# A change to a kernel

A Trainium2 kernel in Tile for eight cores. Each change is traced through the code before it is run; then its result is given, and at the end why.

## The inputs

From the reference program:

~~~python
D_MODEL = 1024
BATCH = 1
SEQ = 1024
DEPTH = 2
GRID_W = 64
CTX_LEN = 256
N_MIXERS = 2
HEAD_DIM = 64
NORM_EPS = 1e-6
ATTN_SCALE = HEAD_DIM ** -0.5
A_HEADS = 16
A_KV_HEADS = 4
A_GROUP = A_HEADS // A_KV_HEADS
A_WIDTH = A_HEADS * HEAD_DIM
A_KV_WIDTH = A_KV_HEADS * HEAD_DIM
A_IN = 2 * A_WIDTH + 2 * A_KV_WIDTH
ROPE_THETA = 10000.0
ROPE_AXIS_DIM = HEAD_DIM // 2
ROPE_HALF = ROPE_AXIS_DIM // 2
Q_BLOCK = 128
B_HEADS = 16
B_WIDTH = B_HEADS * HEAD_DIM
B_IN = 4 * B_WIDTH
WIN_R = 8
WIN_C = 16
N_A_LAYERS = (DEPTH + N_MIXERS - 1) // N_MIXERS
N_B_LAYERS = DEPTH // N_MIXERS
kernel_name = "hybrid_gqa_natten_prefix_dit"
_drawn_inputs = setup_float32
def setup_float32(seed: int = 0) -> dict:
    key = jax.random.key(0)
    ks = jax.random.split(key, 20)
    f32 = jnp.float32
    d = D_MODEL
    nrm = lambda k, shp, s: (jax.random.normal(k, shp, f32) * s)
    return {
        "x": nrm(ks[0], (BATCH, SEQ, d), 1.0),
        "c": nrm(ks[1], (BATCH, d), 1.0),
        "ctx": nrm(ks[2], (BATCH, CTX_LEN, d), 1.0),
        "c_ctx": nrm(ks[3], (d,), 1.0),
        "norm_g": 1.0 + nrm(ks[4], (DEPTH, d), 0.02),
        "w_mod": nrm(ks[5], (DEPTH, d, 3 * d), 0.5 * d ** -0.5),
        "b_mod": nrm(ks[6], (DEPTH, 3 * d), 0.01),
        "a_w_in": nrm(ks[7], (N_A_LAYERS, d, A_IN), d ** -0.5),
        "a_q_norm_g": 1.0 + nrm(ks[8], (N_A_LAYERS, HEAD_DIM), 0.02),
        "a_k_norm_g": 1.0 + nrm(ks[9], (N_A_LAYERS, HEAD_DIM), 0.02),
        "a_w_out": nrm(ks[10], (N_A_LAYERS, A_WIDTH, d), A_WIDTH ** -0.5),
        "b_w_in": nrm(ks[11], (N_B_LAYERS, d, B_IN), d ** -0.5),
        "b_rpb": nrm(ks[12], (N_B_LAYERS, B_HEADS, 2 * WIN_R - 1, 2 * WIN_C - 1), 0.02),
        "b_w_out": nrm(ks[13], (N_B_LAYERS, B_WIDTH, d), B_WIDTH ** -0.5),
        "final_norm_g": 1.0 + nrm(ks[14], (d,), 0.02),
    }
def setup_float32(seed=0):
    import zlib
    import numpy as np
    out = dict(_drawn_inputs(seed))
    spreads = {}
    factors = {'ctx': 3.171,
     'norm_g': 8.0,
     'b_mod': 8.0,
     'a_q_norm_g': 8.0,
     'a_k_norm_g': 8.0,
     'b_rpb': 59.029,
     'final_norm_g': 8.337}
    for name, (base, spread) in spreads.items():
        noise = np.random.default_rng([zlib.crc32(name.encode()), seed]).standard_normal(out[name].shape)
        drawn = base * np.exp(spread * noise) if base else spread * noise
        out[name] = __import__('jax').numpy.asarray(drawn.astype(out[name].dtype))
    for name, factor in factors.items():
        out[name] = (out[name] * factor).astype(out[name].dtype)
    return out
def setup_inputs():
    return {k: jnp.asarray(v).astype(jnp.bfloat16) for k, v in setup_float32(0).items()}
~~~

## The kernel

This version passes the check below. Parts that the changes do not touch are left out, as marked.

~~~python
import numpy as np
import ml_dtypes
from concourse import bass, mybir
F32 = mybir.dt.float32
F32R = mybir.dt.float32r
F16 = mybir.dt.float16
BF = mybir.dt.bfloat16
ACT = mybir.ActivationFunctionType
ALU = mybir.AluOpType
AX = mybir.AxisListType
G8 = [list(range(8))]
NEG = -30000.0
# ... lines 13 to 21 left out
def _tables():
    p = np.arange(128)
    d = p % 64
    axis, half, i = d // 32, (d % 32) // 16, d % 16
# ... lines 26 to 41 left out
    ms = np.where(ok, 0.0, NEG)
    mt = ms.T
    ch = np.zeros((128, 832), np.float32)
# ... lines 45 to 56 left out
    cb = np.zeros((128, 192), np.float32)
# ... lines 58 to 66 left out
def kernel(tc, ins, outs):
    nc = tc.nc
    out = outs[0]
    V, S, P, T = nc.vector, nc.scalar, nc.gpsimd, nc.tensor
# ... lines 71 to 76 left out
    with tc.sbuf_pool(name="w", bufs=1) as wp, tc.sbuf_pool(name="k", bufs=1) as kp, \
            tc.sbuf_pool(name="t", bufs=2) as tp, \
            tc.psum_pool(name="pa", bufs=2) as pa, tc.psum_pool(name="pb", bufs=4) as pb:
        def bank(shape, dt=F32, name="bk"):
            return pb.tile(shape, dt, name=name, tag="bk")
        def big(shape, dt=F32, name="bg"):
            return pa.tile(shape, dt, name=name, tag="bg")
        S.preload_act_table_set("natural_log_exp_and_others")
        dma = nc.sync.dma_start
        def after(d, ref):
            tc.add_manual_dep(d.ins, ref.ins.name, mybir.DependencyInfo(
# ... lines 88 to 92 left out
        cb = kp.tile([128, 192], BF, name="cb")
        cf = kp.tile([128, 256], F32, name="cf")
        ch = kp.tile([128, 832], F16, name="ch")
        tab = kp.tile([128, 2, 160], F32, name="tab")
        wm = [wp.tile([128, 8, 384], BF, name="wm0", tag="wm")]
        wa = wp.tile([128, 8, 2560], BF, name="wa", tag="wa")
        wao = wp.tile([128, 8, 1024], BF, name="wao", tag="wao")
        gfb = wp.tile([128, 1024], BF, name="gfb")
        rp = kp.tile([30, 31], BF, name="rp")
# ... lines 102 to 104 left out
        wbv = ins["b_w_in"][0].rearrange("(k p) c -> p k c", p=128)
        dma(out=cb[:], in_=cb_d[:, :])
        dma(out=vec[0:8, :], in_=ins["c"][0].rearrange("(a b) -> a b", b=128))
        dma(out=vec[8:16, :], in_=ins["c_ctx"][:].rearrange("(a b) -> a b", b=128))
        dma(out=cin, in_=ins["ctx"][0])
        dma(out=xin, in_=ins["x"][0])
        dma(out=wm[0][:], in_=wmv[0])
        dma(out=vec2[0:16, :], in_=ins["norm_g"][:, :].rearrange("l (a b) -> (l a) b", b=128))
        dma(out=vec2[16:22, :], in_=ins["b_mod"][:, :].rearrange("l (a b) -> (l a) b", b=128))
        for u, nm in enumerate(("a_q_norm_g", "a_k_norm_g")):
            dma(out=vec2[22 + u:23 + u, :].rearrange("o (v d) -> o v d", v=2),
                in_=ins[nm][:, :].unsqueeze(1).broadcast_to([1, 2, 64]))
        dma(out=rp[:], in_=ins["b_rpb"][0].rearrange("h a b -> (h a) b"))
        dma(out=ch[:], in_=ch_d[:, :])
        dma(out=cf[:], in_=cf_d[:, :])
        dma(out=wa[:, :, 1024:1280], in_=wav[:, :, 1024:1280])
        idb, idf, idh = cb[:, 0:128], cf[:, 0:128], ch[:, 0:128]
        ones64 = ch[:, 128:192]
        onr = kp.tile([128, 128], F32R, name="onr")
        blr = kp.tile([128, 128], F32R, name="blr")
        one_f = tp.tile([128, 128], F32, name="one_f", tag="lnv")
# ... lines 126 to 132 left out
        vps = bank([128, 16], BF, "vps")
# ... lines 134 to 138 left out
        S.activation(sc[:, 1], sc[:, 0], ACT.Exp, scale=-1.0)
        S.activation(sc[:, 2], sc[:, 1], ACT.Ln, bias=1.0)
        S.activation(sc[:, 1], sc[:, 2], ACT.Exp, scale=-1.0)
# ... lines 142 to 146 left out
        def matvec(l):
            ps = bank([128, 3, 4], name="mps")
# ... lines 149 to 153 left out
        def modloc(l, ps):
# ... lines 155 to 158 left out
            V.tensor_add(loc[:], loc[:],
                         vt[:, 16 + 3 * l:19 + 3 * l].unsqueeze(2).broadcast_to([128, 3, 2]))
# ... lines 161 to 166 left out
        def modfin(l, al):
            m = al[:].rearrange("p r s v -> p (r s) v")
            a = kp.tile([128, 2, 8], F32, name=f"a{l}")
            sh = kp.tile([128, 2, 8], F32, name=f"sh{l}")
            gt = kp.tile([128, 2, 8], F32, name=f"gt{l}")
            gn = (g0T, g1T)[l]
            for v in range(2):
                ref = V.scalar_tensor_tensor(a[:, v], m[:, 8:16, v], 1.0, gn, ALU.add, ALU.mult)
                V.tensor_copy(sh[:, v], m[:, 0:8, v])
                V.tensor_copy(gt[:, v], m[:, 16:24, v])
            return a, sh, gt, ref
        xT = kp.tile([128, 8, 160], F32, name="xT", tag="xT")
        sq0 = tp.tile([128, 8, 160], F32R, name="sq0", tag="x5")
        xp = bank([128, 8, 128], BF, "xp")
        xc = bank([128, 8, 32], BF, "xc")
# ... lines 182 to 185 left out
        V.tensor_copy(xT[:, :, 128:160], xc[:])
        S.activation(sq0[:, :, 128:160], xc[:], ACT.Square)
        for k in (0, 4):
            V.tensor_copy(xT[:, k:k + 4, 0:128], xp[:, k:k + 4])
            S.activation(sq0[:, k:k + 4, 0:128], xp[:, k:k + 4], ACT.Square)
        def ssq_mm(ps, sq, k0, n):
            for k in range(k0, k0 + n):
                T.matmul(ps[:], onr[:], sq[:, k, :], start=(k == 0), stop=(k == 7))
        def rstd_from(ps, name):
            lnv = tp.tile([128, 160], F32, name="lnv", tag="lnv")
            rb = kp.tile([128, 160], F32, name=name)
            S.activation(lnv[:], ps[:], ACT.Ln, scale=1.0 / 1024, bias=epsc[:])
            S.activation(rb[:], lnv[:], ACT.Exp, scale=-0.5)
            return rb
        vps2 = bank([128, 32], BF, "vps2")
        T.transpose(vps2[:], vec2[:], idb[0:32, 0:32])
        vt = kp.tile([128, 32], F32, name="vt")
        V.tensor_copy(vt[:], vps2[:])
        g0T, g1T = vt[:, 0:8], vt[:, 8:16]
        mps0 = matvec(0)
        rps0 = bank([128, 160], name="rps")
        ssq_mm(rps0, sq0, 0, 8)
        warm = bank([128, 512], name="warm")
        for k in range(9):
            T.matmul(warm[:], idb, xin[:, 0:512], start=True, stop=True)
        loc0, al0 = modloc(0, mps0)
        with tc.collective(replica_groups=G8, shared_outs=[al0[:]], sems=1) as cc:
# ... lines 213 to 223 stand in the diff
        KC = kp.tile([128, 4, 256], F16, name="KC", tag="KC")
        QB = kp.tile([128, 8, 2, 160], F16, name="QB", tag="QB")
        KBC = kp.tile([128, 4, 256], F16, name="KBC")
        for t_, v_ in ((QB, 0.0), (KBC, 1.0), (KB, 1.0)):
            P.memset(t_[64:128], v_)
        wm.append(wp.tile([128, 8, 384], BF, name="wm1", tag="wm"))
        for d in (
                dma(out=tab[:], in_=tab_d[bass.ds(pid, 1)].rearrange("o p a b -> (o p) a b")),
                dma(out=wa[:, :, 1280:1536], in_=wav[:, :, 1280:1536]),
                dma(out=wm[1][:], in_=wmv[1]),
                dma(out=wa[:, :, 0:512], in_=wav[:, :, 0:512]),
                dma(out=wa[:, :, 512:1024], in_=wav[:, :, 512:1024])):
            after(d, mod_ref)
        hhi = kp.tile([128, 8, 160], F16, name="hhi", tag="hhi")
        hlo = kp.tile([128, 8, 160], F16, name="hlo", tag="hlo")
        hc_ = h32[:, :, 128:160]
        V.tensor_mul(hc_, hc_, a0[:, 1].unsqueeze(2).broadcast_to([128, 8, 32]))
        V.tensor_add(hc_, hc_, sh0[:, 1].unsqueeze(2).broadcast_to([128, 8, 32]))
        for k in range(8):
            S.activation(h32[:, k, 0:128], h32[:, k, 0:128], ACT.Identity, scale=a0[:, 0, k:k + 1],
                         bias=sh0[:, 0, k:k + 1])
            if k % 2:
                kk = slice(k - 1, k + 1)
                V.tensor_copy(hhi[:, kk], h32[:, kk])
                V.tensor_sub(hlo[:, kk], h32[:, kk], hhi[:, kk])
# ... lines 249 to 254 left out
        for u in (1, 0):
            for w_ in range(2):
                P.tensor_scalar_mul(gtab[:, u, w_], tab[:, w_], gsc[:, w_, u:u + 1])
        def qk_proj(cols, n):
            ps = bank([128, n, 160], name="qps")
            for k in range(8):
                for m in range(n):
                    w_ = wa[:, k, cols + 128 * m:cols + 128 * m + 128]
                    T.matmul(ps[:, m, :], w_, hhi[:, k], start=(k == 0 and m == 0), stop=False,
                             skip_group_check=True)
                    T.matmul(ps[:, m, :], w_, hlo[:, k], start=False, stop=(k == 7), skip_group_check=True)
            return ps
        def qk_tail(ps, n, u):
            sq = tp.tile([128, n, 160], F32R, name="qsq", tag="qsq")
            S.activation(sq[:], ps[:], ACT.Square)
            ss = bank([128, n, 160], name="ssps")
            T.matmul(ss[:], blr[:], sq[:], start=True, stop=True)
            rs = tp.tile([128, n, 160], F32, name="rs", tag="rs")
            S.activation(rs[:], ss[:], ACT.Ln, scale=1.0 / 64, bias=epsc[:])
            S.activation(rs[:], rs[:], ACT.Exp, scale=-0.5)
            rot = tp.tile([128, n, 160], F32, name="rot", tag="rot")
            qg = tp.tile([128, n, 160], F32, name="qg", tag="qg")
            V.stream_shuffle(rot[:], ps[:], SHUF)
            cosb = gtab[:, u, 0].unsqueeze(1).broadcast_to([128, n, 160])
            sinb = gtab[:, u, 1].unsqueeze(1).broadcast_to([128, n, 160])
            P.tensor_mul(rot[:], rot[:], sinb)
# ... lines 281 to 284 left out
        kps = qk_proj(1024, 2)
        vsb = kp.tile([128, 256], F16, name="vsb")
        vcs = kp.tile([32, 256], F16, name="vcs")
        vp = bank([128, 256], name="vp")
        for k in range(8):
            T.matmul(vp[:], hhi[:, k, 0:128], wa[:, k, 1280:1536], start=(k == 0), stop=(k == 7))
        S.copy(vsb[:], vp[:])
# ... lines 292 to 295 left out
        S.copy(ks[64:128, :, 1], kg[64:128])
        S.copy(ks[64:128, :, 0], kg[0:64])
        V.tensor_sub(ks[0:64, :, 0], kg[0:64], khi[:])
        ks_ref = V.tensor_sub(ks[0:64, :, 1], kg[64:128], ks[64:128, :, 1])
        vp2 = bank([32, 256], name="vp2")
        for k in range(8):
            T.matmul(vp2[:], hhi[:, k, 128:160], wa[:, k, 1280:1536], start=(k == 0), stop=(k == 7))
        S.copy(vcs[:], vp2[:])
        VA = kp.tile([128, 8, 256], F16, name="VA", tag="VA")
        VC = kp.tile([32, 8, 256], F16, name="VC", tag="VC")
        loc1, al1 = modloc(1, matvec(1))
        with tc.collective(replica_groups=G8, shared_outs=[KAB[:, 0:5120], VA[:], VC[:], al1[:]], sems=1) as cc:
            (recv,) = cc.sems
            inc = cc.remote_dma_broadcast_einops(
                KA.rearrange("p r g t -> p r (g t)"), ks[:].rearrange("p m a t -> p (m a t)"),
                remote_sem=recv, repeat="R p f -> S p R f")
            inc += cc.remote_dma_broadcast_einops(VA[:], vsb[:], remote_sem=recv, repeat="R p f -> S p R f")
            inc += cc.remote_dma_broadcast_einops(VC[:], vcs[:], remote_sem=recv, repeat="R p f -> S p R f")
            inc += modsend(cc, recv, loc1, al1)
            cc.wait_inc(recv, inc, acquire=[KAB[:, 0:5120], VA[:], VC[:], al1[:]])
        VXa = [tp.tile([128, 4, 576], F16, name="VX", tag="x5") for _ in range(2)]
        VX2 = kp.tile([128, 2, 576], F16, name="VX2", tag="VX2")
        def ones_of(t_):
            return t_[:, :, 0:512].rearrange("p c (g x) -> p c g x", x=128)[:, :, :, 0:64]
        def v_of(t_):
            return t_[:, :, 64:576].rearrange("p c (g x) -> p c g x", x=128)[:, :, :, 0:64]
        VC2 = kp.tile([128, 2, 256], F16, name="VC2")
        for t_ in (VXa[0], VXa[1], VX2):
            P.memset(ones_of(t_), 1.0)
            P.memset(t_[:, :, 512:576], 1.0)
        for d in (
                dma(out=wa[:, :, 1536:2048], in_=wav[:, :, 1536:2048]),
                dma(out=wa[:, :, 2048:2560], in_=wav[:, :, 2048:2560])):
            after(d, ks_ref)
        for a in range(4):
# ... lines 331 to 342 stand in the diff
            ms = slice(m0, m0 + n)
            S.copy(QA[64:128, ms, 1], qg[64:128])
            S.copy(QA[0:64, ms, 0], qg[0:64])
            V.tensor_sub(QB[0:64, ms, 1], qg[64:128], QA[64:128, ms, 1])
# ... lines 347 to 359 stand in the diff
            after(d, kref)
        wbA = wp.tile([128, 8, 2560], BF, name="wbA", tag="wa")
        wbB = wp.tile([128, 8, 512], BF, name="wbB", tag="wm")
        for a, c_ in enumerate((1024, 1536, 0, 512, 2048)):
            after(dma(out=wbA[:, :, 512 * a:512 * a + 512], in_=wbv[:, :, c_:c_ + 512]), kref)
        after(dma(out=wbB[:], in_=wbv[:, :, 2560:3072]), kref)
        def kx(t_, tc_, g, kc):
            if kc < 8:
                return t_[:, kc, g, 0:128]
            return tc_[:, g, 128 * (kc - 8):128 * (kc - 8) + 128]
# ... lines 370 to 390 stand in the diff
                         start=True, stop=True)
            S.activation(QB[64:65, 2 * g:2 * g + 2, :, 0:128],
                         pr[64:65, :].rearrange("o (a b t) -> o a b t", a=2, b=2), ACT.Copy, scale=-1.0)
            pr2 = bank([128, 128], name="mrow2")
# ... lines 395 to 444 stand in the diff
            BSe = kp.tile([128, 2, 14, 64], F16, name="BSe")
            BSi = kp.tile([128, 2, 832], F16, name="BSi")
            for d, Be in ((0, BTe), (1, BSe)):
                for h in range(2):
                    for rho in range(2):
                        pr = slice(64 * rho, 64 * rho + 64)
                        st = h * 15 + 1 - rho
                        P.tensor_add(Be[pr, h], raw[d][pr, :, st:st + 14].rearrange("p c f -> p f c"),
                                     ch[pr, 192 + 64 * d:256 + 64 * d].unsqueeze(1).broadcast_to([64, 14, 64]))
            P.tensor_copy(BTi[:], BTe[:, :, 2:12])
            P.memset(BTi[:, :, 0], NEG)
            P.memset(BTi[64:128, :, 1], NEG)
            P.memset(BTi[0:64, :, 9], NEG)
            P.memset(BSi[:, :, 576:832], 0.0)
            BSv = BSi[:, :, 0:576].rearrange("p h (e c) -> p h e c", c=64)
            P.tensor_copy(BSv, BSe[:, :, 2:11])
# ... lines 461 to 482 stand in the diff
            ze = kp.tile([128, n], F32, name="ze", tag="ze")
            S.activation(zc[:], ps, ACT.Relu, bias=c44[:])
            S.activation(ze[:], zc[:], ACT.Exp, scale=-1.0, bias=c44[:])
# ... lines 486 to 551 stand in the diff
        for t_, v_ in ((KT, 1.0), (QT, 0.0)):
            P.memset(t_[64:128], v_)
        snd = kp.tile([128, 2, 8, 160], F16, name="snd", tag="QA")
        rcv = kp.tile([128, 2, 8, 160], F16, name="rcv", tag="QB")
        ks1, qs1, kr, qr = snd[:, 0], snd[:, 1], rcv[:, 0], rcv[:, 1]
        vs1 = kp.tile([128, 8, 160], F16, name="vs1", tag="sz")[:]
        vr = kp.tile([128, 8, 160], F16, name="vr", tag="hlo")[:]
        zs1 = kp.tile([128, 8, 128], F16, name="zs1", tag="KC")[:]
        sz1 = kp.tile([128, 8, 128], F16, name="sz1", tag="zo")[:]
        def proj(w_of, n_tok, emit):
            for m0, n in ((0, 3), (3, 3), (6, 2)):
                ps = bank([128, n, n_tok], name="p1")
                for m in range(n):
                    for k in range(8):
                        T.matmul(ps[:, m], w_of(m0 + m, k), h1[:, k, 0:n_tok], start=(k == 0), stop=(k == 7))
                emit(m0, n, ps)
        def a2a(dst, src):
            with tc.collective(replica_groups=G8, shared_outs=[dst], sems=1) as cc:
                (recv,) = cc.sems
                inc = cc.remote_dma_broadcast_einops(dst, src, remote_sem=recv, rearrange="R p S f -> S p R f")
                cc.wait_inc(recv, inc, acquire=[dst])
# ... lines 573 to 575 left out
        for m0, n in ((0, 3), (3, 3), (6, 2)):
            ps = bank([128, n, 162], name="pk")
            for k in range(8):
                for m in range(n):
                    T.matmul(ps[:, m], wA(0)(m0 + m, k), xa[:, k], start=(k == 0 and m == 0), stop=(k == 7),
                             skip_group_check=True)
            kp3.append((m0, n, ps))
        rps1 = bank([128, 160], name="rps1")
        ssq_mm(rps1, sq1, 0, 8)
        rb1 = rstd_from(rps1, "rb1")
        h1 = kp.tile([128, 8, 160], F16, name="h1")
        for m0, n, ps in kp3:
            tk = tp.tile([128, n, 160], F32, name="tk", tag="qg")
            V.tensor_mul(tk[:], ps[:, :, 0:160], rb1[:].unsqueeze(1).broadcast_to([128, n, 160]))
            V.tensor_add(ks1[:, m0:m0 + n, 0:128], tk[:, :, 0:128], ps[:, :, 160:161].broadcast_to([128, n, 128]))
            V.tensor_add(ks1[:, m0:m0 + n, 128:160], tk[:, :, 128:160], ps[:, :, 161:162].broadcast_to([128, n, 32]))
        for k in range(0, 8, 2):
            th = tp.tile([128, 2, 160], F32, name="th", tag="rot")
            V.tensor_mul(th[:], xa[:, k:k + 2, 0:160], rb1[:].unsqueeze(1).broadcast_to([128, 2, 160]))
            V.tensor_add(h1[:, k:k + 2], th[:], shx[:, k:k + 2])
        a2a(kr, ks1)
        proj(wA(1024), 128, lambda m0, n, ps: S.mul(qs1[:, m0:m0 + n, 0:128], ps[:], 0.125))
        a2a(qr[:, :, 0:128], qs1[:, :, 0:128])
        for h in range(2):
            r_ = slice(64 * h, 64 * h + 64)
            V.tensor_copy(KT[0:64, h, 0:1024].rearrange("p (r t) -> p r t", r=8), kr[r_, :, 0:128])
            V.tensor_copy(KT[0:64, h, 1024:1280].rearrange("p (r t) -> p r t", r=8), kr[r_, :, 128:160])
        for h in range(2):
            r_ = slice(64 * h, 64 * h + 64)
            V.tensor_copy(QT[0:64, h].rearrange("p (r t) -> p r t", r=8), qr[r_, :, 0:128])
# ... lines 606 to 612 stand in the diff
            c0 = LO[t] // 2
            p1 = [bank([128, 512], name="s1") for _ in range(2)]
            p2 = [bank([128, w2], name="s2") for _ in range(2)]
            for h in range(2):
                r_ = slice(64 * h, 64 * h + 64)
                T.matmul(p1[h][:], qr[r_, t, 0:128], kr[r_, c0:c0 + 4, 0:128], start=True, stop=True)
            for h in range(2):
                r_ = slice(64 * h, 64 * h + 64)
                T.matmul(p2[h][:, w2 - 256:w2], qr[r_, t, 0:128], kr[r_, :, 128:160], start=True, stop=True)
                if inter:
                    T.matmul(p2[h][:, 0:64], qr[r_, t, 0:128], kr[r_, c0 + 4, 0:64], start=True, stop=True)
            for h in range(2):
                mx = tp.tile([128, 2], F32, name="mx1", tag="mx1")
                if inter:
                    b1 = BSi[:, h, 0:512]
                else:
                    e0 = LO[t] - 2 * t + 7 - 1
                    b1 = BSe[:, h, e0:e0 + 8].rearrange("p e c -> p (e c)")
                V.tensor_tensor_reduce(junk[:], p1[h][:], b1, 1.0, -3e38, ALU.add, ALU.max, mx[:, 0:1])
                if inter:
                    V.tensor_tensor_reduce(junk[:, 0:320], p2[h][:], BSi[:, h, 512:832], 1.0, -3e38,
                                           ALU.add, ALU.max, mx[:, 1:2])
                else:
                    V.reduce_max(mx[:, 1:2], p2[h][:], axis=AX.X)
                V.reduce_max(m1[:, t, h:h + 1], mx[:], axis=AX.X)
            pr = bank([128, 256], name="mr1")
            for h in range(2):
                T.matmul(pr[64:65, 128 * h:128 * h + 128], m1[:, t, h:h + 1], idh, start=True, stop=True)
            S.activation(QT[64:65, :, 128 * t:128 * t + 128], pr[64:65, :].rearrange("o (h t) -> o h t", h=2),
                         ACT.Copy, scale=-1.0)
        l1_max(0)
        l1_max(1)
        proj(lambda m, k: wA(2048)(m, k) if m < 4 else wbB[:, k, 128 * m - 512:128 * m - 384], 160,
             lambda m0, n, ps: S.copy(vs1[:, m0:m0 + n], ps[:]))
        a2a(vr, vs1)
        proj(lambda m, k: wbZ[:, k, 128 * m:128 * m + 128], 128,
             lambda m0, n, ps: silu_from(zs1[:, m0:m0 + n].rearrange("p a b -> p (a b)"),
                                         ps[:].rearrange("p a b -> p (a b)"), n * 128))
        a2a(sz1, zs1)
        late = wp.tile([128, 16384], F16, name="late", tag="wa")
        wo2 = late[:, 0:8192].rearrange("p (k c) -> p k c", k=8)
        RA = late[:, 8192:16384].bitcast(BF).rearrange("p (r c) -> p r c", r=8)
        def l1_att(t):
# ... lines 656 to 659 left out
            pts = []
            for h in range(2):
                st = big([128, nb, 128], name="st1")
                q = QT[:, h, 128 * t:128 * t + 128]
                for i in range(nb):
                    kcol = 128 * (u0 + i) if i < nu else 1024 + 128 * (i - nu)
                    T.matmul(st[:, i], KT[:, h, kcol:kcol + 128], q, start=True, stop=(i >= nu))
                    if i < nu:
                        f0 = 2 * t - 2 * (u0 + i)
                        b_ = BTi[:, h, f0 + 4:f0 + 6] if inter else BTe[:, h, f0 + 6:f0 + 8]
                        T.matmul(st[:, i], idh, b_.rearrange("p f c -> p (f c)"), start=False, stop=True)
                pt = tp.tile([128, 7, 128], F16, name=f"pt1{h}", tag=("pt", "pt1")[h])
                S.activation(pt[:, 0:nb], st[:], ACT.Exp)
                pts.append(pt)
            ol = bank([128, 2, 128], name="ol1")
            for i in range(nb):
                vi = u0 + i if i < nu else 8 + i - nu
                for h in range(2):
                    T.matmul(ol[:, h], V1[:, vi, 64 * h:64 * h + 128], pts[h][:, i], start=(i == 0 and h == 0),
                             stop=(i == nb - 1), skip_group_check=True)
            rl = tp.tile([128, 128], F32, name="rl1", tag="rl1")
            S.activation(rl[0:64], ol[64:128, 0], ACT.Ln)
            S.activation(rl[64:128], ol[0:64, 1], ACT.Ln)
            S.activation(rl[:], rl[:], ACT.Exp, scale=-1.0)
            V.tensor_mul(rl[:], rl[:], sz1[:, t])
            for h in range(2):
                r_ = slice(64 * h, 64 * h + 64)
                V.tensor_mul(og[r_, t], ol[r_, h], rl[r_])
        vt1 = bank([128, 8, 128], F16, name="vt1")
        vt2 = bank([128, 2, 128], F16, name="vt2")
        for r in range(8):
            T.transpose(vt1[:, r], vr[:, r, 0:128], idh)
        for r in range(8):
            T.transpose(vt2[32 * (r % 4):32 * (r % 4) + 32, r // 4], vr[:, r, 128:160], idh)
# ... lines 694 to 697 left out
        for t in range(8):
# ... lines 699 to 701 left out
            (V if t % 4 else P).tensor_mul(wo2[:, t], wbo[:, t], gb[:])
        a2a(oT, og)
        fin = big([128, 2, 512], name="fin")
        for a in range(2):
            for k in range(4):
                T.matmul(fin[:, a, 128 * k:128 * k + 128], x1[:, 4 * a + k, 0:128], idf, start=(k == 0), stop=False,
                         skip_group_check=True)
        for a in range(2):
            for k in range(8):
                T.matmul(fin[:, a], oT[:, k], wo2[:, k, 512 * a:512 * a + 512], start=False, stop=(k == 7),
                         skip_group_check=True)
# ... lines 713 to 731 left out
~~~

## The check

Each version is built for the chip and then run in the instruction-level simulator with its race detector on. The run must end, and the outputs must be finite and agree with the reference within bounds. A version can fail by a data race, a semaphore race, a deadlock, NaN or inf, wrong values, a read of memory that it has not written, or a refusal by the build. The simulator fills memory that was never written with NaN and refuses most reads of bytes that still belong to an earlier tile. Tile gives a tile its slot at its first write; tiles of one tag take their slots in the order in which the code first writes them, while other ready work may be reordered; a deadlock over slots is found when the kernel is built. The race detector takes semaphore waits and drains, with what follows from them, as order. Queue order serves between TensorE's matmuls and transposes, except in the row-tile case below; on another engine it does not order a compute instruction's write after an earlier compute instruction's read, whatever the distance. It also counts as data races, when nothing orders them, two engines on one PSUM bank and 32-partition quadrant, reads included; two matmuls from different row tiles of one tiling mode into one bank and quadrant; and two Pool instructions in which different Q7 cores both read or both write the same 16 partitions, the cores being counted from each operand's start partition. A wait on an engine's compute instruction covers its earlier compute instructions. Most reads of SBUF or PSUM bytes last written under another tensor's name are refused, padding included.

## Change 1, to the kernel above

~~~diff
--- before.py
+++ after.py
@@ -213,11 +213,12 @@
             (recv,) = cc.sems
             inc = modsend(cc, recv, loc0, al0)
             cc.wait_inc(recv, inc, acquire=[al0[:]])
-        a0, sh0, gt0, mod_ref = modfin(0, al0)
         rb0 = rstd_from(rps0, "rb0")
         h32 = tp.tile([128, 8, 160], F32, name="xn", tag="x5")
         for k in (0, 4):
             V.tensor_mul(h32[:, k:k + 4], xT[:, k:k + 4], rb0[:].unsqueeze(1).broadcast_to([128, 4, 160]))
+            if k == 0:
+                a0, sh0, gt0, mod_ref = modfin(0, al0)
         KAB = kp.tile([128, 9216], F16, name="KAB", tag="KAB")
         KA = KAB[:, 0:5120].rearrange("p (r g t) -> p r g t", r=8, g=4)
         KB = KAB[:, 5120:9216].rearrange("p (r g t) -> p r g t", r=8, g=4)
@@ -331,12 +332,29 @@
             dma(out=VC2[32 * a:32 * a + 32], in_=VC[:].rearrange("p (b a) c -> p a b c", a=4)[:, a])
         ctx_k = KA[:, :, :, 128:160].rearrange("p r g t -> p g r t")
         kref = P.tensor_copy(KC[:].rearrange("p g (r t) -> p g r t", r=8), ctx_k)
-        for i in range(2):
-            V.tensor_copy(v_of(VXa[i]), VA[:, 4 * i:4 * i + 4].rearrange("p c (g d) -> p c g d", g=4))
+        def k_local():
+            for i in range(2):
+                V.tensor_copy(v_of(VXa[i]), VA[:, 4 * i:4 * i + 4].rearrange("p c (g d) -> p c g d", g=4))
         P.tensor_copy(v_of(VX2), VC2[:].rearrange("p c (g d) -> p c g d", g=4))
         P.tensor_copy(KBC[0:64], KC[64:128])
         for r in range(8):
             P.tensor_copy(KB[0:64, r], KA[64:128, r, :, 0:128])
+        rpf = kp.tile([31, 2, 32], F16, name="rpf")
+        rps = bank([31, 2, 32], name="rpps")
+        for d in range(2):
+            T.matmul(rps[:, d, :], rp[:], cb[0:30, 128 + 32 * d:160 + 32 * d], start=True, stop=True)
+        V.tensor_copy(rpf[:], rps[:])
+        raw = [kp.tile([128, 64, 30], F16, name=f"raw{d}", tag=f"raw{d}") for d in range(2)]
+        for d in range(2):
+            bnd = ch[0:31, 320 + 256 * d:576 + 256 * d].rearrange("p (a y) -> p a y", a=2)
+            for q4 in range(4):
+                ps = bank([128, 16, 30], name="bps")
+                for c in range(16):
+                    cc_ = q4 * 16 + c
+                    for rho in range(2):
+                        T.matmul(ps[64 * rho:64 * rho + 64, c, :], bnd[:, rho, 63 - cc_:127 - cc_],
+                                 rpf[:, 1 - d, 0:30], start=True, stop=True)
+                S.copy(raw[d][:, 16 * q4:16 * q4 + 16], ps[:])
         QA = kp.tile([128, 8, 2, 160], F16, name="QA", tag="QA")
         def q_tail(ps, m0, n):
             qg = qk_tail(ps, n, 0)
@@ -347,13 +365,6 @@
             P.tensor_sub(QB[0:64, ms, 0], qg[0:64], QA[0:64, ms, 0])
             S.copy(QA[64:128, ms, 0], qg[0:64])
             V.tensor_copy(QA[0:64, ms, 1], QA[64:128, ms, 1])
-        prev = None
-        for m0 in (0, 2, 4, 6):
-            ps = qk_proj(128 * m0, 2)
-            if prev is not None:
-                q_tail(prev, m0 - 2, 2)
-            prev = ps
-        q_tail(prev, 6, 2)
         for d in (
                 dma(out=wao[:], in_=ins["a_w_out"][0].rearrange("(k p) c -> p k c", p=128)),
                 dma(out=gfb[:], in_=ins["final_norm_g"][:].rearrange("(o c) -> o c", o=1).broadcast_to([128, 1024]))):
@@ -370,21 +381,30 @@
         zo = kp.tile([128, 8, 160], F16, name="zo", tag="zo")
         m16 = kp.tile([128, 16], F16, name="m16")
         mc16 = kp.tile([128, 4], F16, name="mc16")
-        def l0_max(g):
-            mx = tp.tile([128, 4, 3], F32, name="mx", tag="mx")
-            for j in range(4):
-                lh = QA[:, 2 * g + j // 2, j % 2, 0:128]
-                for q in range(3):
-                    ps = bank([128, 512 if q < 2 else 256], name="smx")
-                    rhs = KA[:, 4 * q:4 * q + 4, g, 0:128] if q < 2 else KC[:, g]
-                    T.matmul(ps[:], lh, rhs, start=True, stop=True)
-                    V.reduce_max(mx[:, j, q:q + 1], ps[:], axis=AX.X)
-            V.reduce_max(m16[:, 4 * g:4 * g + 4], mx[:], axis=AX.X)
-            ps = bank([128, 256], name="smc")
-            for j in range(4):
-                T.matmul(ps[32 * j:32 * j + 32], QA[:, 2 * g + j // 2, j % 2, 128:160], KC[:, g],
-                         start=True, stop=True)
-            V.reduce_max(mc16[:, g:g + 1], ps[:], axis=AX.X)
+        junk = kp.tile([128, 512], F16, name="junk", tag="junk")
+        mx = kp.tile([128, 16, 3], F32, name="mx")
+        def max_j(g, j):
+            def qh(jj):
+                return QA[:, 2 * g + jj // 2, jj % 2, 0:128]
+            ab = [bank([128, 512], name="smx") for _ in range(2)]
+            for q in range(2):
+                T.matmul(ab[q][:], qh(j), KA[:, 4 * q:4 * q + 4, g, 0:128], start=True, stop=True)
+            hd = 4 * g + j
+            for q in range(2):
+                V.reduce_max(mx[:, hd, q:q + 1], ab[q][:], axis=AX.X)
+            if j % 2:
+                ps = bank([128, 2, 256], name="smk")
+                for q in range(2):
+                    T.matmul(ps[:, q], qh(j - 1 + q), KC[:, g], start=True, stop=True)
+                V.reduce_max(mx[:, hd - 1:hd + 1, 2], ps[:], axis=AX.X)
+            if j == 3:
+                V.reduce_max(m16[:, 4 * g:4 * g + 4], mx[:, 4 * g:4 * g + 4], axis=AX.X)
+                ps = bank([128, 256], name="smc")
+                for jj in range(4):
+                    T.matmul(ps[32 * jj:32 * jj + 32], QA[:, 2 * g + jj // 2, jj % 2, 128:160], KC[:, g],
+                             start=True, stop=True)
+                V.reduce_max(mc16[:, g:g + 1], ps[:], axis=AX.X)
+        def mrow(g):
             pr = bank([128, 512], name="mrow")
             for j in range(4):
                 T.matmul(pr[64:65, 128 * j:128 * j + 128], m16[:, 4 * g + j:4 * g + j + 1], idh,
@@ -395,50 +415,60 @@
             T.matmul(pr2[64:65, :], mc16[:, g:g + 1], idh, start=True, stop=True)
             S.activation(QB[64:65, 2 * g:2 * g + 2, :, 128:160],
                          pr2[64:65, :].rearrange("o (a b t) -> o a b t", a=2, b=2), ACT.Copy, scale=-1.0)
-        def l0_att(g):
-            qa = QA[:, 2 * g:2 * g + 2].rearrange("p a b t -> p (a b) t")
-            qb = QB[:, 2 * g:2 * g + 2].rearrange("p a b t -> p (a b) t")
-            ol = bank([128, 2, 2, 128], name="ol")
-            def vx(kc, par):
-                t_ = VXa[kc // 4][:, kc % 4] if kc < 8 else VX2[:, kc - 8]
-                return t_[:, 128 * g + 64 * (1 - par):128 * g + 64 * (1 - par) + 128]
-            def gated(o_, n_, sl_):
-                rl = tp.tile([128, 2, n_], F32, name="rl", tag=f"rl{n_}")
-                S.activation(rl[0:64], o_[64:128, 0], ACT.Ln)
-                S.activation(rl[64:128], o_[0:64, 1], ACT.Ln)
-                S.activation(rl[:], rl[:], ACT.Exp, scale=-1.0)
-                V.tensor_mul(rl[:], rl[:], sz[:, 2 * g:2 * g + 2, sl_])
-                V.tensor_mul(zo[0:64, 2 * g:2 * g + 2, sl_], o_[0:64, 0], rl[0:64])
-                V.tensor_mul(zo[64:128, 2 * g:2 * g + 2, sl_], o_[64:128, 1], rl[64:128])
-            for c2 in range(5):
-                st = big([128, 2, 4, 128], name="st")
-                for u in range(2):
-                    kc = 2 * c2 + u
-                    T.matmul(st[:, u], kx(KA, KC, g, kc), qa[:, :, 0:128], start=True, stop=False)
-                    T.matmul(st[:, u], kx(KB, KBC, g, kc), qb[:, :, 0:128], start=False, stop=True)
-                pt = tp.tile([128, 2, 2, 2, 128], F16, name="pt", tag="pt")
-                S.activation(pt[:].rearrange("p u a b t -> p (u a b t)"), st[:].rearrange("p u a t -> p (u a t)"),
-                             ACT.Exp)
-                for u in range(2):
-                    kc = 2 * c2 + u
-                    for par in range(2):
-                        T.matmul(ol[:, par], vx(kc, par), pt[:, u, :, par, :], start=(kc == 0 and par == 0),
-                                 stop=(kc == 9), skip_group_check=True)
-            gated(ol, 128, slice(0, 128))
-            cq = big([128, 2, 512], name="cq")
-            stc = cq[:, 0, 0:256].rearrange("p (u a t) -> p u a t", u=2, a=4)
+        def vx(g, kc, par):
+            t_ = VXa[kc // 4][:, kc % 4] if kc < 8 else VX2[:, kc - 8]
+            return t_[:, 128 * g + 64 * (1 - par):128 * g + 64 * (1 - par) + 128]
+        def gated(g, o_, n_, sl_):
+            rl = tp.tile([128, 2, n_], F32, name="rl", tag=f"rl{n_}")
+            S.activation(rl[0:64], o_[64:128, 0], ACT.Ln)
+            S.activation(rl[64:128], o_[0:64, 1], ACT.Ln)
+            S.activation(rl[:], rl[:], ACT.Exp, scale=-1.0)
+            V.tensor_mul(rl[:], rl[:], sz[:, 2 * g:2 * g + 2, sl_])
+            V.tensor_mul(zo[0:64, 2 * g:2 * g + 2, sl_], o_[0:64, 0], rl[0:64])
+            V.tensor_mul(zo[64:128, 2 * g:2 * g + 2, sl_], o_[64:128, 1], rl[64:128])
+        def qab(g):
+            return (QA[:, 2 * g:2 * g + 2].rearrange("p a b t -> p (a b) t"),
+                    QB[:, 2 * g:2 * g + 2].rearrange("p a b t -> p (a b) t"))
+        pts, ols, cqs = {}, {}, {}
+        def st_(g, c2):
+            qa, qb = qab(g)
+            st = big([128, 2, 4, 128], name="st")
+            for u in range(2):
+                kc = 2 * c2 + u
+                T.matmul(st[:, u], kx(KA, KC, g, kc), qa[:, :, 0:128], start=True, stop=False)
+                T.matmul(st[:, u], kx(KB, KBC, g, kc), qb[:, :, 0:128], start=False, stop=True)
+            pt = tp.tile([128, 2, 2, 2, 128], F16, name="pt", tag="pt")
+            S.activation(pt[:].rearrange("p u a b t -> p (u a b t)"), st[:].rearrange("p u a t -> p (u a t)"),
+                         ACT.Exp)
+            pts[g, c2] = pt
+        def pv_(g, c2):
+            if c2 == 0:
+                ols[g] = bank([128, 2, 2, 128], name="ol")
+            for u in range(2):
+                kc = 2 * c2 + u
+                for par in range(2):
+                    T.matmul(ols[g][:, par], vx(g, kc, par), pts[g, c2][:, u, :, par, :],
+                             start=(kc == 0 and par == 0), stop=(kc == 9), skip_group_check=True)
+        def cst_(g):
+            qa, qb = qab(g)
+            cq = bank([128, 384], name="cq")
+            stc = cq[:, 0:256].rearrange("p (u a t) -> p u a t", u=2, a=4)
             for u in range(2):
                 T.matmul(stc[:, u], kx(KA, KC, g, 8 + u), qa[:, :, 128:160], start=True, stop=False)
                 T.matmul(stc[:, u], kx(KB, KBC, g, 8 + u), qb[:, :, 128:160], start=False, stop=True)
             ptc = tp.tile([128, 2, 2, 2, 32], F16, name="ptc", tag="ptc")
-            S.activation(ptc[:].rearrange("p u a b t -> p (u a b t)"), cq[:, 0, 0:256],
-                         ACT.Exp)
-            olc = cq[:, 1, 0:128].rearrange("p (q a t) -> p q a t", q=2, a=2)
+            S.activation(ptc[:].rearrange("p u a b t -> p (u a b t)"), cq[:, 0:256], ACT.Exp)
+            cqs[g] = (cq, ptc)
+        def cpv_(g):
+            cq, ptc = cqs[g]
+            olc = cq[:, 256:384].rearrange("p (q a t) -> p q a t", q=2, a=2)
             for u in range(2):
                 for par in range(2):
-                    T.matmul(olc[:, par], vx(8 + u, par), ptc[:, u, :, par, :], start=(u == 0 and par == 0),
+                    T.matmul(olc[:, par], vx(g, 8 + u, par), ptc[:, u, :, par, :], start=(u == 0 and par == 0),
                              stop=(u == 1), skip_group_check=True)
-            gated(olc, 32, slice(128, 160))
+        def fin_(g):
+            gated(g, ols[g], 128, slice(0, 128))
+            gated(g, cqs[g][0][:, 256:384].rearrange("p (q a t) -> p q a t", q=2, a=2), 32, slice(128, 160))
         def bias_tables():
             BTe = kp.tile([128, 2, 14, 64], F16, name="BTe")
             BTi = kp.tile([128, 2, 10, 64], F16, name="BTi")
@@ -461,22 +491,6 @@
             P.memset(BSv[0:64, :, 8], NEG)
             P.memset(BSv[64:128, :, 0], NEG)
             return BTe, BTi, BSe, BSi
-        rpf = kp.tile([31, 2, 32], F16, name="rpf")
-        rps = bank([31, 2, 32], name="rpps")
-        for d in range(2):
-            T.matmul(rps[:, d, :], rp[:], cb[0:30, 128 + 32 * d:160 + 32 * d], start=True, stop=True)
-        V.tensor_copy(rpf[:], rps[:])
-        raw = [kp.tile([128, 64, 30], F16, name=f"raw{d}", tag=f"raw{d}") for d in range(2)]
-        for d in range(2):
-            bnd = ch[0:31, 320 + 256 * d:576 + 256 * d].rearrange("p (a y) -> p a y", a=2)
-            for q4 in range(4):
-                ps = bank([128, 16, 30], name="bps")
-                for c in range(16):
-                    cc_ = q4 * 16 + c
-                    for rho in range(2):
-                        T.matmul(ps[64 * rho:64 * rho + 64, c, :], bnd[:, rho, 63 - cc_:127 - cc_],
-                                 rpf[:, 1 - d, 0:30], start=True, stop=True)
-                S.copy(raw[d][:, 16 * q4:16 * q4 + 16], ps[:])
         sz = kp.tile([128, 8, 160], F16, name="sz", tag="sz")
         def silu_from(dst, ps, n):
             zc = kp.tile([128, n], F32, name="zc", tag="zc")
@@ -486,66 +500,104 @@
             S.activation(ze[:], ze[:], ACT.Ln, bias=1.0)
             S.activation(ze[:], ze[:], ACT.Exp, scale=-1.0)
             V.tensor_mul(dst, ze[:], ps)
-        for m0, n in ((0, 3), (3, 3), (6, 2)):
+        def z_(b):
+            n = (3, 3, 2)[b]
             ps = bank([128, n, 160], name="zps")
             for m in range(n):
                 for k in range(8):
-                    c_ = 1536 + 128 * (m0 + m)
+                    c_ = 1536 + 128 * (3 * b + m)
                     T.matmul(ps[:, m, :], wa[:, k, c_:c_ + 128], hhi[:, k], start=(k == 0), stop=(k == 7))
-            silu_from(sz[:, m0:m0 + n].rearrange("p a b -> p (a b)"), ps[:].rearrange("p a b -> p (a b)"), n * 160)
-        l0_max(0)
-        l0_max(1)
-        for g in range(3):
-            if g in (1, 2):
-                l0_max(g + 1)
-            l0_att(g)
-            if g == 1:
-                BTe, BTi, BSe, BSi = bias_tables()
-            if g == 0:
-                a1, sh1, gt1, _ = modfin(1, al1)
-                shx = kp.tile([128, 8, 160], F16, name="shx", tag="hlo")
-                P.tensor_copy(shx[:, :, 0:128], sh1[:, 0].unsqueeze(2).broadcast_to([128, 8, 128]))
-                P.tensor_copy(shx[:, :, 128:160], sh1[:, 1].unsqueeze(2).broadcast_to([128, 8, 32]))
-                gb = kp.tile([128, 1024], F16, name="gb", tag="VC")
-                dg = kp.tile([128, 8, 128], F16, name="dg", tag="zc")
-                on16 = kp.tile([128, 128], F16, name="on16")
-                V.memset(on16[:], 1.0)
-                for k in range(8):
-                    V.tensor_scalar_mul(dg[:, k], idh, gt1[:, 0, k:k + 1])
-                for a in range(2):
-                    ps = bank([128, 512], name="gps")
-                    T.matmul(ps[:], on16[:], dg[:, 4 * a:4 * a + 4].rearrange("p a b -> p (a b)"), start=True, stop=True)
-                    S.copy(gb[:, 512 * a:512 * a + 512], ps[:])
-        y3 = [bank([128, n, 160], name="yps") for n in (3, 3, 2)]
-        def yproj(ks_):
-            for m in range(8):
-                for k in ks_:
-                    T.matmul(y3[m // 3][:, m % 3], wao[:, k, 128 * m:128 * m + 128], zo[:, k],
-                             start=(k == 0 and m % 3 == 0), stop=(k == 7), skip_group_check=True)
-        yproj(range(6))
-        l0_att(3)
-        wbo = kp.tile([128, 8, 1024], BF, name="wbo", tag="KAB")
-        dma(out=wbo[:], in_=ins["b_w_out"][0].rearrange("(k p) c -> p k c", p=128))
-        yproj((6, 7))
-        x1 = kp.tile([128, 8, 160], F32, name="x1")
-        xa = tp.tile([128, 8, 162], F16, name="xa", tag="x5")
-        sq1 = tp.tile([128, 8, 160], F32R, name="sq1", tag="x5")
-        for v in range(2):
-            V.tensor_copy(xa[:, :, 160 + v:161 + v], sh1[:, v].unsqueeze(2))
-        for b, n in enumerate((3, 3, 2)):
-            ms = slice(3 * b, 3 * b + n)
-            for m in range(n):
-                mm = 3 * b + m
-                V.scalar_tensor_tensor(x1[:, mm, 0:128], y3[b][:, m, 0:128], gt0[:, 0, mm:mm + 1],
-                                       xT[:, mm, 0:128], ALU.mult, ALU.add)
-                S.activation(xa[:, mm, 0:128], x1[:, mm, 0:128], ACT.Copy, scale=a1[:, 0, mm:mm + 1])
-            cs = x1[:, ms, 128:160]
-            V.tensor_mul(cs, y3[b][:, :, 128:160], gt0[:, 1, ms].unsqueeze(2).broadcast_to([128, n, 32]))
-            V.tensor_add(cs, cs, xT[:, ms, 128:160])
-            P.tensor_mul(xa[:, ms, 128:160], cs, a1[:, 1, ms].unsqueeze(2).broadcast_to([128, n, 32]))
-            P.tensor_mul(sq1[:, ms], x1[:, ms], x1[:, ms])
-        wbZ = wp.tile([128, 8, 1024], BF, name="wbZ", tag="wao")
-        dma(out=wbZ[:], in_=wbv[:, :, 3072:4096])
+            silu_from(sz[:, 3 * b:3 * b + n].rearrange("p a b -> p (a b)"), ps[:].rearrange("p a b -> p (a b)"), n * 160)
+        ENG = mybir.EngineType
+        with tc.manual_schedule(engines={ENG.PE, ENG.Activation, ENG.DVE}):
+            qps = [qk_proj(0, 2), qk_proj(256, 2)]
+            q_tail(qps[0], 0, 2)
+            qps.append(qk_proj(512, 2))
+            q_tail(qps[1], 2, 2)
+            qps.append(qk_proj(768, 2))
+            q_tail(qps[2], 4, 2)
+            k_local()
+            max_j(0, 0)
+            q_tail(qps[3], 6, 2)
+            z_(0)
+            max_j(0, 1)
+            z_(1)
+            max_j(0, 2)
+            z_(2)
+            max_j(0, 3)
+            mrow(0)
+            a1, sh1, gt1, _ = modfin(1, al1)
+            st_(0, 0)
+            for g in range(4):
+                for c2 in range(5):
+                    if c2 < 4:
+                        st_(g, c2 + 1)
+                        if g < 3:
+                            max_j(g + 1, c2)
+                        elif c2 in (1, 2, 3):
+                            yproj(c2 - 1, range(6))
+                    else:
+                        cst_(g)
+                        if g < 3:
+                            mrow(g + 1)
+                    pv_(g, c2)
+                    if c2 == 0 and g > 0:
+                        fin_(g - 1)
+                    if g == 3 and c2 == 0:
+                        y3 = [bank([128, n, 160], name="yps") for n in (3, 3, 2)]
+                        def yproj(b, ks_):
+                            for k in ks_:
+                                for m in range((3, 3, 2)[b]):
+                                    mm = 3 * b + m
+                                    T.matmul(y3[b][:, m], wao[:, k, 128 * mm:128 * mm + 128], zo[:, k],
+                                             start=(k == 0 and m == 0), stop=(k == 7), skip_group_check=True)
+                    if g == 0 and c2 == 2:
+                        shx = kp.tile([128, 8, 160], F16, name="shx", tag="hlo")
+                        P.tensor_copy(shx[:, :, 0:128], sh1[:, 0].unsqueeze(2).broadcast_to([128, 8, 128]))
+                        P.tensor_copy(shx[:, :, 128:160], sh1[:, 1].unsqueeze(2).broadcast_to([128, 8, 32]))
+                        BTe, BTi, BSe, BSi = bias_tables()
+                        gb = kp.tile([128, 1024], F16, name="gb", tag="VC")
+                        dg = kp.tile([128, 8, 128], F16, name="dg", tag="zc")
+                        on16 = kp.tile([128, 128], F16, name="on16")
+                        V.memset(on16[:], 1.0)
+                        V.tensor_mul(dg[:], idh.unsqueeze(1).broadcast_to([128, 8, 128]),
+                                     gt1[:, 0].unsqueeze(2).broadcast_to([128, 8, 128]))
+                    if g == 0 and c2 in (3, 4):
+                        a = c2 - 3
+                        ps = bank([128, 512], name="gps")
+                        T.matmul(ps[:], on16[:], dg[:, 4 * a:4 * a + 4].rearrange("p a b -> p (a b)"),
+                                 start=True, stop=True)
+                        S.copy(gb[:, 512 * a:512 * a + 512], ps[:])
+                cpv_(g)
+                if g < 3:
+                    st_(g + 1, 0)
+            fin_(3)
+            wbo = kp.tile([128, 8, 1024], BF, name="wbo", tag="KAB")
+            dma(out=wbo[:], in_=ins["b_w_out"][0].rearrange("(k p) c -> p k c", p=128))
+            x1 = kp.tile([128, 8, 160], F32, name="x1")
+            xa = tp.tile([128, 8, 162], F16, name="xa", tag="x5")
+            sq1 = tp.tile([128, 8, 160], F32R, name="sq1", tag="x5")
+            for b in range(3):
+                yproj(b, (6, 7))
+            for v in range(2):
+                V.tensor_copy(xa[:, :, 160 + v:161 + v], sh1[:, v].unsqueeze(2))
+            for b, n in enumerate((3, 3, 2)):
+                ms = slice(3 * b, 3 * b + n)
+                for m in range(n):
+                    mm = 3 * b + m
+                    V.scalar_tensor_tensor(x1[:, mm, 0:128], y3[b][:, m, 0:128], gt0[:, 0, mm:mm + 1],
+                                           xT[:, mm, 0:128], ALU.mult, ALU.add)
+                    S.activation(xa[:, mm, 0:128], x1[:, mm, 0:128], ACT.Copy, scale=a1[:, 0, mm:mm + 1])
+                cs = x1[:, ms, 128:160]
+                V.tensor_mul(cs, y3[b][:, :, 128:160], gt0[:, 1, ms].unsqueeze(2).broadcast_to([128, n, 32]))
+                V.tensor_add(cs, cs, xT[:, ms, 128:160])
+                P.tensor_mul(xa[:, ms, 128:160], cs, a1[:, 1, ms].unsqueeze(2).broadcast_to([128, n, 32]))
+                if b < 2:
+                    P.tensor_mul(sq1[:, ms], x1[:, ms], x1[:, ms])
+                else:
+                    S.activation(sq1[:, ms], x1[:, ms], ACT.Square)
+            wbZ = wp.tile([128, 8, 1024], BF, name="wbZ", tag="wao")
+            dma(out=wbZ[:], in_=wbv[:, :, 3072:4096])
         KT = kp.tile([128, 2, 1280], F16, name="KT", tag="xT")
         QT = kp.tile([128, 2, 1024], F16, name="QT", tag="VA")
         V1 = tp.tile([128, 10, 192], F16, name="V1", tag="x5")
@@ -606,7 +658,6 @@
         ogt = kp.tile([128, 2, 8, 128], F16, name="ogt", tag="raw1")
         og, oT = ogt[:, 0], ogt[:, 1]
         m1 = kp.tile([128, 8, 2], F16, name="m1")
-        junk = kp.tile([128, 512], F16, name="junk", tag="junk")
         def l1_max(t):
             inter = 2 <= t <= 5
             w2 = 320 if inter else 256
~~~

### Trace

1. The hunks in order.
 - `modfin(0, al0)` moves between the two `h32` multiplies; it touches `a0`, `sh0`, `gt0`, `mod_ref`.
 - The `v_of(VXa[i])` copies become `k_local()`; the `rpf`/`raw` block moves up and takes tag `bk` banks `rpps` and `bps`.
 - The old Q projection loop goes away.
 - `l0_max` splits into `max_j` (banks `smx` twice, `smk`, `smc`) and `mrow` (`mrow`, `mrow2`); `mx` becomes one `[128, 16, 3]` tile; `junk` is declared earlier.
 - `l0_att` splits into `st_`, `pv_`, `cst_`, `cpv_`, `fin_`; `cq` changes from `big([128, 2, 512])` to `bank([128, 384])`.
 - The `raw` block is removed from its old place.
 - The z loop becomes `z_(b)`; one `tc.manual_schedule` block over PE, Activation and DVE holds the sequence; `y3` and `yproj` move inside group 3; `sq1` for b=2 moves to the scalar engine.
 - The late `junk` line is removed.

2. `modfin`: `h32[:, 0:4]` is multiplied first, then `a0` is made, then `h32[:, 4:8]`. The first readers of `a0` and `sh0` come after the loop (`hc_`), and `mod_ref` is bound before `after(d, mod_ref)`. Every name is bound in time.

3. `rpf` and `raw`: they read `rp`, `cb` and `ch`, all loaded at the start. `bias_tables` reads `raw` later. Eight `bps` banks rotate through tag `bk`, each freed by one `S.copy`. The four `after` loads still follow `kref`, which is still issued first.

4. `max_j` operands: `smx` is 512 fp32, exactly one bank. `smk` is 2 x 256 fp32, one bank. Does the second `start=True` in `smk` damage the first half? The Trainium skill's PSUM page says the flag clears bits and not data, and the q=0 result is a finished single matmul, so its numbers stay. `V.reduce_max(mx[:, hd - 1:hd + 1, 2], ...)` fills column 2 for both heads at j=1 and j=3, so all 12 values of a group are written before the m16 reduction at j=3. That closes.

5. `k_local` writes the value columns of `VXa` before the first `pv_`. The columns of ones were set by `P.memset` earlier. `pv_(0, 0)` reads both parts after their writers.

6. `yproj` bits: k is outermost, `start` holds only for k=0 and m=0, and the other m slices find clear bits and overwrite. At most 3 x 160 = 480 fp32 fit a bank. The later call with k=6,7 has no start and adds. Good as arithmetic.

7. Pool `pb` next: `tc.psum_pool(name="pb", bufs=4)`, with every `bank` under `tag="bk"`. Four slots exist in all; `pa` takes two tiles of 4 KiB, which is the other four of the eight banks. Does the rotation always find a free slot under the fixed PE order? The opening: `qps[0]`, `qps[1]`, `ss` of tail 0, `qps[2]` make four. `ss` of tail 1 takes a slot freed by tail 0, whose instructions precede it. `qps[3]` and the z banks continue alike: each wait is for readers placed earlier.

8. Groups 0 to 2. At g=1, c2=0: `ols[0]` and `cq` of group 0 are live, and `max_j(2, 0)` takes two `smx` slots, four in all. `pv_(1, 0)` needs one for `ols[1]`; the `smx` slots are freed by DVE reductions already issued. Then `fin_(0)` frees two. At c2=4, `ols[1]` and `cq` are live, and `mrow`, `mrow2` take the other two. A middle trip, g=1 and c2=3: `ols[1]`, two `smx` and `smk`, four; `smc` waits only for earlier reductions. No stall is permanent here.

9. Group 3, by hand.
 - c2=0: `st_(3, 1)` uses `big`. `pv_(3, 0)` first writes `ols[3]`. `fin_(2)` frees `ols[2]` and the group 2 `cq`. `y3` is only declared. Live: `ols[3]`, 1.
 - c2=1: `yproj(0, range(6))` first writes `y3[0]`. Live: 2.
 - c2=2: `y3[1]`. Live: 3.
 - c2=3: `y3[2]`. Live: 4, every slot of `bk`.
 - c2=4: `cst_(3)` runs `cq = bank([128, 384], name="cq")` and its first matmul needs a fifth slot.

10. Which of the four can be released before that matmul? `y3[b]` is read only by the `x1` lines, which come after `yproj(b, (6, 7))`. Those read `zo[:, 6]` and `zo[:, 7]`, written by `fin_(3)`. `fin_(3)` gates both `ols[3]` and `cqs[3]`, the latter being the very tile that lacks a slot. So none of the `y3` slots can be freed first.

11. Can `ols[3]` be freed first? Its readers are the `gated` calls in `fin_(3)`, and those need the last `pv_(3, 4)` (kc 8 and 9, `stop=(kc == 9)`). In the code the order is `cst_(3)`, then `pv_(3, 4)`. The region is `tc.manual_schedule(engines={ENG.PE, ...})`, which by its name and arguments keeps the written order on PE. The `cst_(3)` matmul stands in the PE stream ahead of `pv_(3, 4)`. The cycle is: `cq` slot waits for `ols[3]` release, that waits for `fin_(3)`, that waits for `pv_(3, 4)`, that waits behind the `cq` matmul.

12. Does the old code show the difference? There `cq` was a `big` tile in `pa`, so three `y3` banks plus `ol` of group 3 filled exactly the four `bk` slots with no fifth needed. The new `cq` in `bk` is the extra one. In groups 0 to 2 no `y3` is live, which is why only group 3 fails.

13. The remaining places. `wbo` under tag `KAB` follows all group 3 reads of `KA` and `KB`; `xa` and `sq1` under `x5` follow all reads of `VXa`; `dg` under `zc` follows the z work. `sq1` on the scalar engine is an fp32 source with the same tile form as `sq0`. None fails earlier.

14. Forecast: the slot count is certain on every schedule that keeps the written PE order, since five tiles are needed at once in four slots and no release can come first. Slot deadlocks are found at build time, ahead of any wrong value or race. The only open point is whether the manual block permits PE reordering, which its purpose contradicts. A deadlock is expected.

Verdict before the run: it deadlocks (chance of passing: 5 in 100).

### Result

The version deadlocked.

~~~text
concourse.bass_interp.DeadlockException: Deadlock detected!
Tile KT_1712 (needed by I-1715, InstMemset from kernel.py::605) is waiting for a slot of tag 'xT' of pool 'k' (bufs=1); all of that tag's slots are held by xT_162.
Tile rcv_1718 (needed by I-1828, InstRemoteDMABroadcastHostgenTriggerAnt from kernel.py::621) is waiting for a slot of tag 'QB' of pool 'k' (bufs=1); all of that tag's slots are held by QB_265.
Tile wbZ_1709 (needed by I-1710, InstDMACopy from kernel.py::600) is waiting for a slot of tag 'wao' of pool 'w' (bufs=1); all of that tag's slots are held by wao_121.
Tile cq_1629 (needed by I-1630, InstMatmult from kernel.py::457) is waiting for a slot of tag 'bk' of pool 'pb' (bufs=4); all of that tag's slots are held by ol_1526, yps_1545, yps_1546, yps_1547.
Tile late_2120 (needed by I-2212, InstTensorTensor from kernel.py::753) is waiting for a slot of tag 'wa' of pool 'w' (bufs=1); all of that tag's slots are held by wbA_730.
If the tiles on a line above must be live at the same time, raise bufs= for their tag or give some of them another tag.
Core 0, ins I-1631, InstMatmult from kernel.py::458 deadlocked waiting for instruction I-1630, InstMatmult from kernel.py::457 to start in instruction I-1631
Core 0, ins I-1632, InstMatmult from kernel.py::457 deadlocked waiting for instruction I-1631, InstMatmult from kernel.py::458 to start in instruction I-1632
Core 0, ins I-1633, InstMatmult from kernel.py::458 deadlocked waiting for instruction I-1631, InstMatmult from kernel.py::458 to start in instruction I-1633
Core 0, ins I-1633, InstMatmult from kernel.py::458 deadlocked waiting for instruction I-1632, InstMatmult from kernel.py::457 to start in instruction I-1633
Core 0, ins I-1635, InstActivation from kernel.py::460 deadlocked waiting for instruction I-1631, InstMatmult from kernel.py::458 to complete in instruction I-1635
[cut]
~~~

## Trying a fix

Steps 9 to 11 found it: the message's cq_1629, first written by I-1630, is the fifth bk tile, with ol_1526 and yps_1545, yps_1546 and yps_1547 holding all four. Only group 3 lacks a slot, so only its cq moves, to pa, where no later st follows.

~~~diff
--- before.py
+++ after.py
@@ -452,5 +452,5 @@
         def cst_(g):
             qa, qb = qab(g)
-            cq = bank([128, 384], name="cq")
+            cq = (big if g == 3 else bank)([128, 384], name="cq")
             stc = cq[:, 0:256].rearrange("p (u a t) -> p u a t", u=2, a=4)
             for u in range(2):
~~~

In group 3 cq waits only for the Exp that reads st_(3, 3), issued earlier; then cq and st_(3, 4) fill the two bg slots, and ol with three yps the four bk slots. Nothing else needs a slot before fin_(3). Groups 0 to 2 keep bank, because cq beside two st tiles would overfill bg. The PSUM total is unchanged. The remaining risk is a race or wrong value in the code after this point that the deadlock hid. Chance of passing: 85 in 100.

The patched version passed the check.

The run confirms that giving group 3's `cq` a `bg` slot ends the deadlock and that no second fault stood behind it; the patched version was not run on a chip. This cures the fault. It gives up the change's move of `cq` for group 3. "would overfill bg" is false: in the other groups the `st` tiles would take turns in one slot. Writing `y3[2]` after `fin_(3)` would also do.

## Why change 1 failed

The rule, one slot per live tile of a tag with slots taken at first write, comes from the stated check. The deadlock itself shows that the `manual_schedule` block holds the written order: could `pv_(3, 4)` and the gating of `ols[3]` run ahead of `cst_(3)`, a slot would come free. Before the change `cq` was a `big` tile, outside `bk`.

On a chip. The build stops while the instructions are being ordered, so no program exists and nothing reaches a chip.

The trace in hindsight. The forecast was right. Steps 9 to 11 decided it. Step 3 is false: "The four `after` loads still follow `kref`"; the printed lines tie eight loads to `kref`: `wao`, `gfb`, five pieces of `wbA`, and `wbB`. Step 11 rested on a guess about `manual_schedule` "by its name and arguments"; the waits printed lie inside `cst_(3)`, among matmuls into one tile and the Exp that reads it, so they do not show it; the deadlock shows that the block holds the written order on at least one of its engines, but not that this one is PE: on Activation too the gating of `ols[3]` stands behind the Exp of `cst_(3)`.

To carry over. When a change moves a tile into another pool tag or interleaves groups under a fixed engine order, count the live tiles of that tag at each first write, in the last group as well as a middle one. Then check that some holder's last reader does not depend on work placed behind that write.
